# Forward pass of several attention and MLP layers over 512 tokens

A Trainium2 kernel in Tile, and a series of changes to it. Each change is traced through the code, then its result is given.

The kernel keeps features on the 128 partitions and tokens along the free dimension, and streams every weight chunk through `load`, `cut` and a unit's `body`. `cut` splits a raw chunk into a high part on ScalarE and a low part on VectorE, and `mm3` forms each product from three matmuls into a PSUM bank. Split chunks lie in 3 `wh` slots, or in `u` slots where `keep` is set, and activations lie in 67 `u` slots. Generators in `self.active` emit the side work; `free` compares counts of live tiles with `CAP`, so that a `wh` tile is written in the code only when a slot is counted free. Norms over the 1024 features sum eight squares per state and reduce them across partitions with a matmul against `onesd`.

## The inputs

The reference program's inputs, by name, type and shape:

~~~text
x: float32 [1, 512, 1024]
mem: float32 [1, 256, 1024]
norm_mix: float32 [2, 1024]
norm_mlp: float32 [2, 1024]
a_w_in: float32 [1, 1024, 2560]
a_conv: float32 [1, 3, 768]
b_w_q: float32 [1, 1024, 1024]
b_q_norm: float32 [1, 64]
b_lam: float32 [1, 4, 64]
b_subln: float32 [1, 128]
kv_norm: float32 [1024]
w_kv: float32 [1024, 1536]
k_norm: float32 [64]
mem_norm: float32 [1024]
w_mem_kv: float32 [2, 1024, 512]
mem_q_norm: float32 [2, 64]
mem_k_norm: float32 [2, 64]
w_o: float32 [2, 1024, 1024]
w_up: float32 [2, 1024, 4096]
w_down: float32 [2, 4096, 1024]
g_pre_mix_2: float32 [1, 1024]
w_in_2: float32 [1, 1024, 2560]
conv_w_2: float32 [1, 31, 1, 512]
conv_b_2: float32 [1, 512]
conv_ln_g_2: float32 [1, 512]
conv_ln_b_2: float32 [1, 512]
attn_norm_g_2: float32 [1, 8, 64]
w_out_2: float32 [1, 1024, 1024]
g_post_mix_2: float32 [1, 1024]
g_pre_ffn_2: float32 [1, 1024]
w_gate_2: float32 [1, 1024, 2816]
w_up_2: float32 [1, 1024, 2816]
w_down_2: float32 [1, 2816, 1024]
g_post_ffn_2: float32 [1, 1024]
~~~

## The kernel

This version passes the check below. Parts that the changes do not touch are left out, as marked.

~~~python
import math
from contextlib import ExitStack
import numpy as np
import concourse.bass as bass
import concourse.tile as tile
from concourse import mybir
F32 = mybir.dt.float32
F32R = mybir.dt.float32r
BF16 = mybir.dt.bfloat16
AF = mybir.ActivationFunctionType
ALU = mybir.AluOpType
AX = mybir.AxisListType
PSUM = bass.MemoryType.PSUM
P = 128
T = 512
D = 1024
KD = D // P
M = 256
EPS = 1e-6
SUBLN_EPS = 1e-5
LAM_INIT = 0.8 - 0.6 * float(np.exp(-0.3))
NEG = -1.0e30
CW = 1024
EXP_LN_SET = 6
VEC = {}
# ... lines 26 to 34 left out
NVEC = _n
CSTS = {
# ... lines 37 to 40 left out
CST = {}
# ... lines 42 to 45 left out
NCST = _n
def shape_constants():
# ... lines 48 to 71 left out
    put("cos", np.tile(co, (16, 1)))
    put("sin", np.tile(np.concatenate([-si, si]), (8, 1)))
    return {"cst" + k: np.concatenate([c[n] for n, _ in v], axis=1).astype(np.float32) for k, v in CSTS.items()}
SHUF = [8 * (r // 8 ^ 1) + r % 8 for r in range(32)]
ROT = slice(48, 80)
HEADS = list(range(16, 64)) + list(range(16)) + list(range(64, 128))
B_ORDER = (("qm",), ("kq", 0), ("v", 0), ("kq", 1), ("v", 1), ("kq", 2), ("v", 2), ("wo", (3, 0, 1)), ("wo", (2,)))
C_ORDER = (("g", 0), ("q", 0), ("v", 0), ("g", 1), ("q", 1), ("g", 2), ("g", 3), ("v", 1), ("q", 2), ("q", 3))
NSLOT = 67
KORDER = ("e0", "e1", "c0", "c1", "c2", "c3", "e2", "e3")
KFLAGS = (("Ec0", "Ec1", "conv"), (), (), ("Ec2", "Ec3"))
INFLIGHT, INB, INC, RESERVE, SLICE, BACK = 5, 5, 8, 1, 2, 1500
ROOM, FEW, UROOM = 9, 6, 12
CAP = {"u": NSLOT, "pt": 4, "wh": 3, "b": 8}
NFIRST = 112
NEVER = 1e18
LATE, MARGIN = 200, 800
class Token:
    def __init__(self, live, tag):
        self.live, self.tag = live, tag
        live[tag] += 1
    def __del__(self):
        self.live[self.tag] -= 1
class View:
    def __init__(self, ap, token=None):
        self.ap, self.token = ap, token
        self.tensor, self.shape, self.dtype, self.space = ap.tensor, ap.shape, ap.dtype, ap.space
    def __getitem__(self, i):
        return View(self.ap[i], self.token)
    def rearrange(self, *a, **k):
        return View(self.ap.rearrange(*a, **k), self.token)
    def bitcast(self, dt):
        return View(self.ap.bitcast(dt), self.token)
    def spread(self, shape):
        return View(self.ap.unsqueeze(2).to_broadcast(shape), self.token)
def bare(x):
    return x.ap if isinstance(x, View) else x
class Engine:
    def __init__(self, k, eng, kind):
        self.k, self.eng, self.kind, self.t = k, eng, kind, 0.0
    def cost(self, name, out, ins):
# ... lines 113 to 117 left out
        n = max([x.free_size() for x in [out] + ins])
        one = sum(x.free_size() == 1 for x in ins) if n > 1 else 0
        if self.kind == "act":
            return (52 if ins[0].space == PSUM else 94) + 93 * one + 0.833 * n
        if name == "reciprocal":
            return 65 + 8.3 * n
        two = name in ("tensor_copy", "tensor_scalar") and all(x.space != PSUM for x in [out] + ins)
        return 67 + 62 * one + (0.52 if two else 1.042) * n
    def __getattr__(self, name):
# ... lines 127 to 146 left out
    def __init__(self, tiles):
        self.tiles = tiles
    def __getitem__(self, i):
        a, b = i[1].start, i[1].stop
        return self.tiles[a // T][:, a % T:a % T + b - a]
class Unit:
    def __init__(self, ap, body, gain=None, before=None, keep=False):
        self.ap, self.body, self.gain, self.before, self.keep, self.last = ap, body, gain, before, keep, False
class K:
    def __init__(self, ctx, tc, a, out, stage=99):
        self.tc, self.nc, self.a, self.out, self.ctx = tc, tc.nc, a, out, ctx
        self.uid = 0
        pool = lambda name, bufs, **k: ctx.enter_context(tc.tile_pool(name=name, bufs=bufs, **k))
        self.cp = pool("cp", 1)
        self.wr = pool("wr", 3)
        self.wh = pool("wh", CAP["wh"])
        self.sm = pool("sm", 40)
        self.kp = pool("kp", 4)
        self.sp = pool("sp", NSLOT)
        self.pp = pool("pp", CAP["pt"])
        self.ps = pool("ps", CAP["b"], space=PSUM)
        self.dp = pool("dp", 1, space=bass.MemoryType.DRAM)
        self.units, self.active, self.cond, self.queue, self.flags, self.items, self.first = [], [], {}, [], set(), set(), {}
        self.ready, self.writer, self.busy, self.now, self.dma_t, self.tight, self.idle = {}, {}, {}, 0.0, 0.0, False, False
        self.bank_free = [0.0] * CAP["b"]
        self.live = {x: 0 for x in CAP}
        nc = self.nc
        self.pe, self.act, self.dve = Engine(self, nc.tensor, "pe"), Engine(self, nc.scalar, "act"), Engine(self, nc.vector, "dve")
# ... lines 175 to 177 left out
    def name(self, s):
        self.uid += 1
        return f"{s}_{self.uid}"
    def phase(self, *pools):
        if self.phase_stack is not None:
            self.phase_stack.close()
        self.phase_stack = ExitStack()
        self.fp = {n: self.phase_stack.enter_context(self.tc.tile_pool(name=n, bufs=b)) for n, b in pools}
    def tile2k(self, shape, dt, s):
        pad = [P, T] if len(shape) == 2 else [P, 2, T // 2]
        return View(self.sp.tile(shape, dt, tag="u", name=self.name(s), padded_shape=pad), Token(self.live, "u"))
    def pair(self, n=T, s="s"):
        if n <= M:
            t = self.tile2k([P, 2, n], F32R, s)
            return t[:, 0], t[:, 1]
        return self.tile2k([P, n], F32R, s + "h"), self.tile2k([P, n], F32R, s + "l")
    def tmp(self, n=T, s="t"):
        return self.tile2k([P, n], F32, s)
    def probs(self, st, g):
        if ("pT", g) not in st:
            st["pT", g] = View(self.pp.tile([P, 4, M], F32, tag="pt", name=self.name("pT")), Token(self.live, "pt"))
            st["c", g] = 0
        return st["pT", g]
    def small(self, n, s="sm"):
        return View(self.sm.tile([P, n], F32, tag="sm", name=self.name(s), padded_shape=[P, 16]))
    def bank(self, n=T, s="g"):
        b = View(self.ps.tile([P, n], F32, tag="b", name=self.name(s), padded_shape=[P, T]))
        self.live["b"] += 1
        self.busy[b.tensor.name] = self.bank_free.pop(0)
        return b
    def drop(self, *banks):
        for b in banks:
            self.live["b"] -= 1
            self.bank_free.append(self.busy[b.tensor.name])
    def v(self, name):
        o, w = VEC[name]
        return self.vec[:, o:o + w]
    def when(self, *tiles, **tags):
        return tiles, tags
    def free(self, **tags):
        least = {"u": FEW if self.tight else NSLOT, "b": 8, "pt": 1, "wh": 1}
        return all(self.live[t] + min(n, least[t]) - (RESERVE if self.idle and t == "b" and n > RESERVE else 0) <= CAP[t]
                   for t, n in tags.items())
    def at(self, tiles):
        t = 0.0
        for x in tiles:
            if callable(x):
                x = x()
                if x is None:
                    return NEVER
                if isinstance(x, float):
                    t = max(t, x)
                    continue
                if isinstance(x, (list, tuple)):
                    t = max(t, self.at(x))
                    continue
            t = max(t, self.ready.get(x.tensor.name, NEVER))
        return t
    def spawn(self, g):
        self.active.append(g)
        self.cond[g] = ((), {})
    def later(self, g, *flags):
        self.queue.append((g, flags))
    def advance(self, g):
        c = next(g, NEVER)
        if c is NEVER:
            self.active.remove(g)
            self.items.discard(g)
            del self.cond[g]
        else:
            self.cond[g] = c or ((), {})
    def step(self, late=LATE):
        self.now = max(self.now, self.pe.t)
        self.feed()
        started = NEVER
        while self.queue and len(self.items) < self.limit and self.flags.issuperset(self.queue[0][1]):
# ... lines 254 to 262 left out
            started = NEVER
            del self.first[g]
            self.queue.pop(0)
            self.items.add(g)
            self.spawn(g)
            self.advance(g)
        went, soonest = False, started
        for g in list(self.active):
# ... lines 271 to 274 left out
            if t <= self.now:
                self.advance(g)
                went = True
            else:
                soonest = min(soonest, t)
        return went, soonest
    def until(self, test, soft=False):
        n = 0
        while not test():
            self.idle = n > 0
            went, soonest = self.step()
            self.idle = False
            if not went:
                if soonest < NEVER:
                    self.now = max(self.now, soonest)
                elif soft:
                    return
                elif not self.tight:
                    self.tight = True
                    continue
            self.tight = False
            n += 1
            assert n < 3000, (self.flags, [g.__name__ for g in self.active], len(self.queue), self.live)
    def need(self, *flags):
        self.until(lambda: self.flags.issuperset(flags))
    def written(self, *tiles):
        self.until(lambda: self.at(tiles) < NEVER)
    def flag(self, f):
        self.flags.add(f)
    def add(self, ap, body, gain=None, before=None, keep=False):
        self.units.append(Unit(ap, body, gain, before, keep))
    def last_use(self):
        self.units[-1].last = True
    def feed(self):
        U = self.units
        while self.loaded < min(len(U), self.ncut + 3):
            u = U[self.loaded]
            if u.before is not None:
                u.before()
            self.raw[self.loaded] = self.load(u.ap)
            self.loaded += 1
        while self.cuts < min(self.loaded, self.unit + 3):
            g = self.cut(self.cuts)
            self.active.insert(self.cuts - self.ncut, g)
            n = -(-U[self.cuts].ap.shape[1] // T)
            self.cond[g] = ((self.raw[self.cuts],), {"u": 2 * n} if U[self.cuts].keep else {"wh": 1})
            self.cuts += 1
    def execute(self):
        self.loaded = self.cuts = self.ncut = 0
        self.raw, self.hl = {}, {}
        for self.unit, u in enumerate(self.units):
            self.until(lambda: self.unit in self.hl)
            for _ in u.body(self.hl.pop(self.unit)) or ():
                self.step(LATE + MARGIN)
            if u.last:
                self.xn = self.xnext = None
        self.until(lambda: not self.active and not self.queue)
    def high(self, to, src, scale=None):
        if scale is None:
            self.act.activation(to[0], src, AF.Copy)
        else:
            self.act.activation(to[0], src, AF.Copy, scale=scale)
    def low(self, to, src, scale=None):
        if scale is None:
            self.dve.tensor_sub(to[1], src, to[0].bitcast(F32))
        else:
            self.dve.scalar_tensor_tensor(to[1], src, scale, to[0].bitcast(F32), op0=ALU.mult, op1=ALU.subtract)
    def split(self, to, src, scale=None):
        self.high(to, src, scale)
        self.low(to, src, scale)
    def split_later(self, to, src, scale=None, f=None):
        def g(to, src):
            yield self.when(src)
            self.high(to, src, scale)
            yield self.when(to[0])
            self.low(to, src, scale)
            if f is not None:
                self.flag(f)
        self.spawn(g(to, src))
    def load(self, ap):
        n = ap.shape[1]
        raw = self.wr.tile([P, n], F32, tag="wr", name=self.name("wr"), padded_shape=[P, CW])
        self.nc.sync.dma_start(raw, ap)
        self.came(raw, n)
        return raw
    def came(self, t, n):
        self.dma_t = max(self.dma_t, self.now + 1700) + n * 1.42
        self.ready[t.tensor.name], self.writer[t.tensor.name] = self.dma_t, None
    def cut(self, c):
        raw, gain = self.raw[c], self.units[c].gain
        n = raw.shape[1]
        if self.units[c].keep:
            cols = [slice(o, min(n, o + T)) for o in range(0, n, T)]
            hl = [[self.tile2k([P, x.stop - x.start], F32R, "kw") for x in cols] for _ in range(2)]
            for i, x in enumerate(cols):
                self.high((hl[0][i],), raw[:, x])
            yield self.when(hl[0][-1])
            for i, x in enumerate(cols):
                self.low((hl[0][i], hl[1][i]), raw[:, x])
            del self.raw[c]
            self.hl[c] = Chunk(hl[0]), Chunk(hl[1])
            self.ncut += 1
            return
        t = View(self.wh.tile([P, 2, n], F32R, tag="wh", name=self.name("wh"), padded_shape=[P, 2, CW]), Token(self.live, "wh"))
        if gain is None:
            parts = [((t[:, 0], t[:, 1]), raw)]
        else:
            w = n // gain.shape[1]
            cols = [slice(j * w, (j + 1) * w) for j in range(gain.shape[1])]
            parts = [((t[:, 0, x], t[:, 1, x]), raw[:, x], gain[:, j:j + 1]) for j, x in enumerate(cols)]
        for x in parts:
            self.high(*x)
        yield self.when(t)
        for x in parts:
            self.low(*x)
        del self.raw[c]
        self.hl[c] = t[:, 0], t[:, 1]
        self.ncut += 1
    def mm3(self, ps, w, x, first, last, **kw):
        mm = self.pe.matmul
        mm(ps, w[0], x[0], start=first, stop=False, **kw)
        mm(ps, w[0], x[1], start=False, stop=False, **kw)
        mm(ps, w[1], x[0], start=False, stop=last, **kw)
    def gemm(self, ap, xs, evac, gain=None, need=(), room=0):
        def body(w):
            x = xs()
            k = len(x)
            self.until(lambda: self.free(b=1))
            ps = self.bank()
            for i in range(k):
                sl = slice(i * P, (i + 1) * P)
                self.written(*x[i])
                self.mm3(ps, (w[0][:, sl], w[1][:, sl]), x[i], i == 0, i == k - 1)
                if i % SLICE == SLICE - 1 or i == k - 1:
                    yield
            self.need(*need)
            self.until(lambda: self.free(u=room), soft=True)
            evac(ps)
            self.drop(ps)
        self.add(ap, body, gain)
    def gemm_k(self, aps, n, xs, m, evac, gain=None, need=(), room=0):
        st = {"d": 0}
        for c, ap in enumerate(aps):
            def body(w, c=c):
                x = xs()
                if c == 0:
# ... lines 421 to 431 left out
                if c == len(aps) - 1:
                    self.need(*need)
                    self.until(lambda: self.free(u=room), soft=True)
                    evac(st.pop("ps"))
            k = ap.shape[1] // n
            self.add(ap, body, None if gain is None else gain[:, c * k:(c + 1) * k])
    def gemm_v(self, aps, xs, V, keys, gain=None, need=()):
        st = {"d": 0}
        for c, ap in enumerate(aps):
            def body(w, c=c):
                x = xs()
                if c == 0:
# ... lines 444 to 446 left out
                for k in range(ap.shape[1] // M):
                    d = st["d"]
                    st["d"] += 1
                    self.written(*x[d])
                    wc = slice(k * M, (k + 1) * M)
                    for j in range(4):
                        sl = slice(j * P, (j + 1) * P)
                        self.mm3(ps[j], (x[d][0][:, sl], x[d][1][:, sl]), (w[0][:, wc], w[1][:, wc]),
                                 d == 0 and j % 2 == 0, d == len(x) - 1, skip_group_check=True)
                    yield
                if c == len(aps) - 1:
# ... lines 458 to 465 left out
            k = ap.shape[1] // M
            self.add(ap, body, None if gain is None else gain[:, c * k:(c + 1) * k])
    def neg_rstd(self, dst, m, eps, n=T, rows=P):
        t = self.tmp if n > 16 else self.small
        r0, a, b = t(n, "r0")[:rows], t(n, "ra")[:rows], t(n, "rb")[:rows]
        self.act.activation(a, m, AF.Ln, bias=self.eps[eps][:rows] if eps else 0.0)
        self.act.activation(r0, a, AF.Exp, scale=-0.5)
        self.act.activation(a, r0, AF.Square, scale=math.sqrt(0.5))
        yield self.when(a)
        self.dve.scalar_tensor_tensor(b, m, float(eps), a, op0=ALU.add, op1=ALU.mult)
        self.dve.scalar_tensor_tensor(dst, b, -1.5, r0, op0=ALU.add, op1=ALU.mult)
    def mul_neg(self, dst, src, nr):
        self.dve.scalar_tensor_tensor(dst, src, -1.0, nr, op0=ALU.mult, op1=ALU.mult)
    def sum_begin(self):
        self.sum = {"n": 0, "all": True}
    def sum_add(self, src, st=None):
        sq = self.tmp(src.shape[1], "sq")
        self.act.activation(sq, src, AF.Square)
        def g(sq, st):
            yield self.when(sq)
            st["n"] += 1
            if st["n"] == 1:
                st["acc"] = sq
            elif st["n"] < KD or st["all"]:
                self.dve.tensor_add(st["acc"], st["acc"], sq)
                if st["n"] == KD - 1:
                    st["most"] = st["acc"]
            if st["n"] == KD:
                st["last"] = st["acc"] if st["all"] else sq
        self.spawn(g(sq, st or self.sum))
    def norm_end(self, f, heads=False, tokens=False):
        mm = self.pe.matmul
        st = self.sum
        yield self.when(lambda: [st["last"]] if "last" in st else None, b=RESERVE + 1 + tokens)
        acc = st["last"]
        ms = self.bank(s="ms")
        mm(ms, self.onesd, acc, start=True, stop=True)
        if tokens:
            mt = self.bank(4, "mt")
            for i in range(4):
                mm(mt[:, i:i + 1], acc[:, i * P:(i + 1) * P], self.onesd[:, 0:1], start=True, stop=True)
        del acc
        st.clear()
        yield self.when(ms)
        yield from self.neg_rstd(self.nr, ms, EPS)
        self.flag(f)
        if heads:
            self.dve.tensor_scalar(self.eb, ms, EPS, EPS, op0=ALU.add, op1=ALU.mult)
        self.drop(ms)
        if tokens:
            self.dve.tensor_scalar(self.ebt, mt, EPS, EPS, op0=ALU.add, op1=ALU.mult)
            yield from self.neg_rstd(self.tr, mt, EPS, 4)
            self.dve.tensor_scalar(self.tr, self.tr, -1.0, None, op0=ALU.mult)
            self.drop(mt)
            self.flag(f + "t")
    def fetch(self, d):
# ... lines 522 to 527 left out
    def store(self, d):
        def g(x):
            yield self.when(x)
            if self.leaving.get(d) is x:
                self.nc.sync.dma_start(self.xd[d], x.ap)
                del self.leaving[d]
        self.leaving[d] = self.x.pop(d)
        self.spawn(g(self.leaving[d]))
    def norm_input(self, src, gain=None):
        o = self.pair(s="xn")
        def g(src):
            yield self.when(src)
            self.high(o, src, gain)
            self.sum_add(src)
            yield self.when(o[0])
            self.low(o, src, gain)
        self.spawn(g(src))
        return o
    def run(self, stage):
        nc, a, cp = self.nc, self.a, self.cp
        self.vec = cp.tile([P, NVEC], F32, name="vec")
        self.eps = {}
        for e in (EPS, SUBLN_EPS):
            t = cp.tile([P, 1], F32, name=f"eps{len(self.eps)}")
            nc.vector.memset(t, e)
            self.eps[e] = t
        fill = lambda name, val: (lambda t: (nc.vector.memset(t, val), t)[1])(cp.tile([P, P], F32, name=name))
        self.onesd, self.onesh, self.onesc = fill("onesd", 1.0 / D), fill("onesh", 1.0 / P), fill("onesc", 1.0 / T)
        self.nr = cp.tile([P, T], F32, name="nr")
        self.eb = cp.tile([P, T], F32, name="eb")
        self.tr = cp.tile([P, 4], F32, name="tr")
        self.ebt = View(cp.tile([P, 4], F32, name="ebt"))
        self.cst = cp.tile([P, NCST], F32, name="cst")
        self.x, self.leaving, self.limit = {}, {}, INFLIGHT
        self.xd = [self.dp.tile([P, T], F32, name=f"xd{d}") for d in range(KD)]
# ... lines 563 to 581 left out
    def set_table(self):
        nc = self.nc
        nc.scalar.add_instruction(mybir.InstLoadActFuncSet(
            act_func_set_id=EXP_LN_SET, name=nc.get_next_instruction_name(), engine=mybir.EngineType.Activation))
    def consts(self, which):
        n = sum(w for _, w in CSTS[which])
        t = self.fp["cst"].tile([P, n], F32, name="cst" + which)
# ... lines 589 to 594 left out
    def const(self, pool, name, dt, src):
        t = pool.tile(list(src.shape), dt, name=name)
        self.dve.tensor_copy(t, src)
        return t
    def c(self, name):
        o, w = CST[name]
        return self.cst[:, o:o + w]
    def plan_mem(self, first):
# ... lines 603 to 629 left out
        def evac(ps):
            mr = View(self.cp.tile([P, 4], F32, name="mr"))
            self.until(lambda: self.free(b=1))
            pr = self.bank(2, "mms")
            for i in range(2):
                self.pe.matmul(pr[:, i:i + 1], st["acc"][:, i * P:(i + 1) * P], self.onesd[:, 0:1], start=True, stop=True)
            self.mem = [([self.pair(M, "kT") for _ in range(2)], self.tmp(s="mv")) for _ in range(2)]
            def rest():
                yield self.when(pr)
                yield from self.neg_rstd(mr[:, 0:2], pr, EPS, 2)
                self.drop(pr)
                self.dve.tensor_scalar(mr[:, 2:4], mr[:, 0:2], -1.0, None, op0=ALU.mult)
                self.dve.tensor_scalar(mr[:, 0:2], mr[:, 0:2], 0.125, None, op0=ALU.mult)
                yield self.when(mr)
                for l in range(2):
                    for i in range(2):
                        self.spawn(self.mem_keys(l, i, ps[2 * l + i], mr, self.mem[l][0], self.mem[l][1][:, i * M:(i + 1) * M]))
            st.clear()
            self.spawn(rest())
        for d in range(KD):
            def body(w, d=d):
                if d == 0:
                    self.until(lambda: self.free(b=4))
# ... lines 653 to 690 left out
    def gained(self, st, key, ps, gain):
        vg, sq = self.tmp(s="vg"), self.tmp(s="hsq")
        self.act.activation(vg, ps, AF.Copy, scale=gain)
        self.act.activation(sq, ps, AF.Square)
        st[key], st["s" + key] = vg, sq
# ... lines 696 to 831 left out
    def mem_queries(self, l, E):
        qd = {}
        def queries(t):
            def evac(ps):
                r = qd[f"r{t}"] = View(self.kp.tile([P, 8, 2], F32, tag="rq", name=self.name("rq")))
                own = {}
                self.gained(own, "q", ps, self.v(f"mem_q{l}"))
                self.spawn(self.q_norm(own.pop("sq"), r, 0))
                self.spawn(self.half(own, "q", qd, f"m{t}", f"qm{l}{t}"))
                E[6 + t] = self.pair(s="mo")
                st = {}
                for i in range(4):
                    self.later(self.mem_item(t, i, l, qd, st, E[6 + t], f"mo{l}{t}"), f"qm{l}{t}", f"mem{l}0", f"mem{l}1")
            return evac
        return [queries(t) for t in range(2)]
    def plan_a(self):
        nc, a, w = self.nc, self.a, self.a["a_w_in"]
        E = {}
        xs = lambda: self.xn
        st = [{} for _ in range(6)]
        def ec(i):
            def f(ps):
                cs = st[i]["cs"] = self.tmp(s="cs")
                self.dve.tensor_mul(cs, self.nr, self.nr)
                self.dve.tensor_mul(cs, ps, cs)
            return f
# ... lines 858 to 868 left out
        def eb(i):
            def f(ps):
                y = st[i].pop("y")
                self.dve.tensor_mul(y, ps, y)
                E[i] = self.pair(s="E")
                self.split_later(E[i], y)
            return f
# ... lines 876 to 888 left out
        def rest():
            nc.sync.dma_start(self.vec[:, NFIRST:], a["vec"][:, NFIRST:])
            nc.sync.dma_start(self.cst, a["cst"])
            self.came(self.cst, NCST + NVEC)
# ... lines 893 to 901 left out
        for c in range(5):
            def body(wt, c=c):
                if c == 0:
                    box["ps"] = [self.bank(s="k") for _ in range(4)]
# ... lines 906 to 930 left out
        def evac(d):
            def f(ps):
                if d == 0:
                    self.sum_begin()
                    self.xnext = []
                self.dve.tensor_add(self.x[d], self.x[d], ps)
                self.xnext.append(self.norm_input(self.x[d], self.v("norm_mlp0")[:, d:d + 1]))
                if d == KD - 1:
                    E.clear()
                    self.xn, self.xnext = self.xnext, None
                    self.spawn(self.norm_end("nm0"))
            return f
        def Es():
            self.need("mo00", "mo01")
            return [E[i] for i in (6, 7, 0, 1, 2, 3, 4, 5)]
# ... lines 946 to 951 left out
            def evac(ps):
                t = self.tmp(s="u")
                self.mul_neg(t, ps, self.nr)
                self.dve.scalar_tensor_tensor(t, t, 0.0, t, op0=ALU.max, op1=ALU.mult)
                us[c, i] = self.pair(s="us")
                self.split_later(us[c, i], t)
            return evac
        def down(c, d):
            def evac(ps):
                self.dve.tensor_add(self.x[d], self.x[d], ps)
                if d == KD - 1:
                    for i in range(8):
                        del us[c, i]
                if c < 3:
                    return
                if d == 0:
                    self.sum_begin()
                    self.xnext = []
                self.xnext.append(self.norm_input(self.x[d], None if gain is None else gain[:, d:d + 1]))
                self.store(d)
                if d == KD - 1:
                    self.xn, self.xnext = self.xnext, None
                    self.spawn(self.norm_end(f, **kw))
            return evac
# ... lines 976 to 982 left out
    def plan_b(self):
# ... lines 984 to 988 left out
        def begin():
# ... lines 990 to 1005 left out
            self.coef = self.cp.tile([P, 2], F32, name="coef")
# ... lines 1007 to 1009 left out
            self.gsub = self.cp.tile([P, 1], F32, name="gsub")
            self.dve.tensor_scalar(self.gsub, self.v("b_subln"), 1.0 - LAM_INIT, None, op0=ALU.mult)
        def kq(i):
# ... lines 1013 to 1020 left out
            def queries(ps):
                r = qk[i]["r"] = View(self.kp.tile([P, 8, 2], F32, tag="rq", name=self.name("rq")))
# ... lines 1023 to 1031 left out
            for w, evac, gain in ((a[f"w_k{i}"], keys, gkv), (a[f"w_q{i}"], queries, gq)):
                self.gemm_k([w[c] for c in range(2)], M, xs, 2, evac, gain, need=("nB",), room=UROOM)
        def wo(w, tiles, last):
            flags = [f"E{2 * i + b}" if i < 3 else f"mo1{b}" for i in tiles for b in range(2)]
            k = 2 * len(tiles)
            cols = P if k == 6 else CW // k
            for c in range(D // cols):
                def body(wt, c=c):
                    ahead = range(c * cols // P, min(KD, (c + 2) * cols // P))
                    if self.free(u=len(ahead) + 2 * ROOM):
# ... lines 1042 to 1083 left out
                def queries(ps):
                    begin()
                    for t in range(2):
                        qm[t](ps[t])
                        self.drop(ps[t])
# ... lines 1089 to 1181 left out
    def plan_c(self):
# ... lines 1183 to 1186 left out
        def begin():
# ... lines 1188 to 1196 left out
            self.nones = self.fp["cst"].tile([P, P], F32R, name="nones")
# ... lines 1198 to 1200 left out
        def gate(i):
            def eg(ps):
# ... lines 1203 to 1205 left out
                def g():
                    yield self.when(t)
                    s = ys["s", i] = self.tmp(s="sg")
                    self.act.activation(s, t, AF.Abs)
                    self.act.activation(s, s, AF.Exp, scale=-1.0)
                    self.act.activation(s, s, AF.Ln, bias=1.0)
                    yield self.when(s)
                    self.dve.scalar_tensor_tensor(s, t, 0.0, s, op0=ALU.max, op1=ALU.add)
                    yield self.when(s)
                    self.act.activation(s, s, AF.Exp, scale=-1.0)
                    self.flag(f"sg{i}")
# ... lines 1217 to 1220 left out
                def g():
                    yield self.when(glu, lambda: ys["s", i] if f"sg{i}" in self.flags else None)
                    self.dve.tensor_mul(glu, glu, ys.pop(("s", i)))
                    yield from self.conv(i, glu, ys)
# ... lines 1225 to 1240 left out
                for b in range(2):
                    st = {"S": {}, "A": {}}
                    for j in (3, 2, 1, 0):
                        self.later(self.stick_item(i, b, j, qk[i], V, st, out, E))
            self.gemm(w[8 + i], xs, eq, need=("nC",))
            self.gemm(w[12 + i], xs, ek)
        def values(n):
            w = a[f"w_in_v{n}"]
            self.gemm_v([w[c] for c in range(2)], xs, V, (2 * n, 2 * n + 1), need=("nCt",))
        for seq in C_ORDER:
            {"g": gate, "q": qkv, "v": values}[seq[0]](*seq[1:])
        self.last_use()
        yt, banks, kept, sums = {}, {}, {}, [{"n": 0, "all": False} for _ in range(2)]
        half = [slice(0, M), slice(M, T)]
        def evac(h, d, ps):
            if h == 0:
                yt[d] = self.tmp(s="yo")
            self.sum_add(ps, sums[h])
            self.act.activation(yt[d][:, half[h]], ps, AF.Copy, scale=self.v("g_post_mix")[:, d:d + 1])
            if d == KD - 1:
                if h == 1:
                    E.clear()
                self.spawn(self.post_half(h, sums[h], yt, self.v("g_pre_ffn"), "np"))
        def part(k, h, w, o):
            x = E[KORDER[k]]
            self.written(*x)
            for i in range(4):
                wc = slice(o + i * P, o + (i + 1) * P)
                self.mm3(banks[h, i // 2][:, i % 2 * M:(i % 2 + 1) * M], (w[0][:, wc], w[1][:, wc]),
                         (x[0][:, half[h]], x[1][:, half[h]]), k == 0 and i % 2 == 0, k == KD - 1, skip_group_check=True)
                if i % 2:
                    yield
        def four(h):
            for i in range(4):
                evac(h, i, banks[h, i // 2][:, i % 2 * M:(i % 2 + 1) * M])
                if i % 2:
                    self.drop(banks.pop((h, i // 2)))
        def one(h, d, w):
            self.until(lambda: self.free(b=1))
            ps = self.bank(M)
            for k in range(KD):
                x = E[KORDER[k]]
                sl = slice(k * P, (k + 1) * P)
                self.mm3(ps, (w[0][:, sl], w[1][:, sl]), (x[0][:, half[h]], x[1][:, half[h]]), k == 0, k == KD - 1)
                if k % 4 == 3:
                    yield
            evac(h, d, ps)
            self.drop(ps)
        for c in range(4):
            def body(w, c=c):
                self.need(*KFLAGS[c])
                if c == 0:
                    self.until(lambda: self.free(b=4))
                    banks.update({(h, p): self.bank(s="k") for h in range(2) for p in range(2)})
                for k in range(2):
                    for h in range(2 if 2 * c + k < KD - 1 else 1):
                        yield from part(2 * c + k, h, w, k * T)
                if c == 3:
                    kept[0] = w
                    four(0)
            self.add(a["w_out_k"][c], body)
        for d in range(4, KD):
            def body(w, d=d):
                if d == 4:
                    for i in range(KD):
# ... lines 1306 to 1358 left out
    def stick_item(self, i, b, j, qk, V, st, out, E):
        skip = dict(skip_group_check=True)
        S, A = st["S"], st["A"]
# ... lines 1362 to 1400 left out
        if j > 0:
            return
        yield self.when(lambda: [x for j2 in range(4) for x in (A[j2], V[i, j2])] if len(A) == 4 and (i, 3) in V else None, b=RESERVE + 1)
        po = self.bank(s="spv")
        for j2 in range(4):
            self.pe.matmul(po[:, j2 * P:], V[i, j2], A.pop(j2), start=j2 == 0, stop=j2 == 3)
        V["n", i] = V.get(("n", i), 0) + 1
        if V["n", i] == 2:
            for j2 in range(4):
                del V[i, j2]
        yield self.when(po)
        if "sq" not in out:
# ... lines 1413 to 1418 left out
        if out["n"] < 2:
            return
        yield self.when(sq, b=RESERVE + 1)
        p2 = self.bank(s="sms")
        self.pe.matmul(p2, self.c("bd64"), sq, start=True, stop=True)
        yield self.when(p2)
        nf = self.tmp(s="nf")
# ... lines 1426 to 1430 left out
    def norm_half(self, st, dst):
        yield self.when(lambda: [st["most"]] if "most" in st else None, b=RESERVE + 1)
        ms = self.bank(M, "ms")
        self.pe.matmul(ms, self.onesd, st["most"], start=True, stop=False)
        yield self.when(lambda: [st["last"]] if "last" in st else None, b=RESERVE)
        self.pe.matmul(ms, self.onesd, st["last"], start=False, stop=True)
        st.clear()
        yield self.when(ms)
        yield from self.neg_rstd(dst, ms, EPS, M)
        self.drop(ms)
    def post_half(self, h, st, ys, then, f):
        nc = self.nc
        cols = slice(h * M, (h + 1) * M)
        nr = self.tmp(M, "nh")
        yield from self.norm_half(st, nr)
        yield self.when(nr)
        st, before = {"n": 0, "all": False}, None
        if h == 0:
            self.xnext = []
        for d in range(KD):
            if self.dve.t > self.now + BACK:
                yield self.when(lambda: self.dve.t - BACK)
            x, y = self.x[d][:, cols], ys[d][:, cols]
            self.dve.tensor_mul(y, y, nr)
            self.dve.tensor_sub(x, x, y)
            if h == 1:
                del ys[d]
            if then is None:
                nc.sync.dma_start(self.out[d * P:(d + 1) * P, cols], x.ap)
# ... lines 1460 to 1464 left out
            self.sum_add(x, st)
            if before is not None:
                self.low(*before)
                self.flag(f"xn{h}{d - 1}")
            before = (o, x, gain)
            if h == 1:
                self.store(d)
        if then is None:
            return
        self.low(*before)
        self.flag(f"xn{h}{KD - 1}")
        self.xn = self.xnext
        del o, before, x, y
        yield from self.norm_half(st, self.nr[:, cols])
        self.flag(f"nf{h}")
    def plan_swiglu(self):
        nc, a = self.nc, self.a
        xs = lambda: self.xn
        us, g, yt = {}, {}, {}
        def eg(f):
            def evac(ps):
                g[f] = self.tmp(s="g")
                self.mul_neg(g[f], ps, self.nr)
                self.act.activation(g[f], g[f], AF.Silu)
            return evac
        def eu(f):
            def evac(ps):
                t = self.tmp(s="u")
                self.mul_neg(t, ps, self.nr)
                self.dve.tensor_mul(t, t, g.pop(f))
                us[f] = self.pair(s="us")
                self.split_later(us[f], t)
            return evac
        half = [slice(0, M), slice(M, T)]
        banks, chunks = {}, []
        def part(h, c, w):
            for k in range(2):
                d = 2 * c + k
                self.need(f"xn{h}{d}")
                x = [z[:, half[h]] for z in self.xnext[d]]
                for i in range(4):
                    wc = slice(k * T + i * P, k * T + (i + 1) * P)
                    self.mm3(banks[h, i // 2][:, i % 2 * M:(i % 2 + 1) * M], (w[0][:, wc], w[1][:, wc]), x,
                             d == 0 and i % 2 == 0, d == KD - 1, skip_group_check=True)
                    if i % 2:
                        yield
        def four(h):
            self.need(f"nf{h}")
            c = half[h]
            for f in range(2):
                if h == 0:
                    g[f], us[f] = self.tmp(s="g"), self.pair(s="us")
                t = self.tmp(M, "u")
                pg, pu = (banks[h, f][:, i * M:(i + 1) * M] for i in range(2))
                self.mul_neg(g[f][:, c], pg, self.nr[:, c])
                self.act.activation(g[f][:, c], g[f][:, c], AF.Silu)
                self.mul_neg(t, pu, self.nr[:, c])
                self.drop(banks.pop((h, f)))
                self.dve.tensor_mul(t, t, g[f][:, c])
                self.split_later([z[:, c] for z in us[f]], t, f=f"us{h}{f}")
                if h == 1:
                    del g[f]
        for c in range(4):
            def body(w, c=c):
                if c == 0:
                    self.until(lambda: self.free(b=4))
                    banks.update({(h, p): self.bank(s="k") for h in range(2) for p in range(2)})
                chunks.append(w)
                yield from part(0, c, w)
                if c == 3:
                    four(0)
                    for i in range(4):
                        yield from part(1, i, chunks.pop(0))
                    four(1)
            self.add(a["w_gu0"][c], body, keep=c >= 2)
        last, sums = {}, [{"n": 0, "all": False} for _ in range(2)]
        def down(c, d):
            def evac(ps):
                if c == 0:
                    yt[d] = self.tmp(s="f")
                    self.act.activation(yt[d], ps, AF.Copy)
                else:
                    self.dve.tensor_add(yt[d], yt[d], ps)
            return evac
        def end(h, d, w, fs):
            self.until(lambda: self.free(b=1))
            ps = self.bank(M)
            for i, f in enumerate(fs):
                sl = slice(i * P, (i + 1) * P)
                x = us[f]
                self.written(*x)
                self.mm3(ps, (w[0][:, sl], w[1][:, sl]), (x[0][:, half[h]], x[1][:, half[h]]), i == 0, i == len(fs) - 1)
                if i % 3 == 2:
                    yield
            if h == 0 and d == 0:
                self.set_table()
            y = yt[d][:, half[h]]
            self.dve.tensor_add(y, y, ps)
            self.drop(ps)
            self.sum_add(y, sums[h])
            self.act.activation(y, y, AF.Copy, scale=self.v("g_post_ffn")[:, d:d + 1])
            if d == KD - 1:
                self.spawn(self.post_half(h, sums[h], yt, None, "ne"))
        f0 = 0
        for c, kf in enumerate((8, 8, 6)):
# ... lines 1570 to 1577 left out
            for d in range(KD):
                if c < 2:
                    def values(c=c, fs=fs):
                        if c == 0:
                            self.need(*(f"us{h}{f}" for h in range(2) for f in range(2)))
                        return [us[f] for f in fs]
                    def evac(ps, c=c, d=d, fs=fs, put=down(c, d)):
                        put(ps)
                        if d == KD - 1:
                            for f in fs:
                                del us[f]
                    self.gemm(a[f"w_down_2{c}"][d], values, evac)
                    continue
                def body(w, d=d, fs=fs):
                    if d == 0:
                        for i in range(KD):
# ... lines 1594 to 1601 left out
def fm(w, k=8):
    r, c = w.shape
    g = r // (k * P)
    a = w.reshape(g, k, P, c // P, P).transpose(0, 3, 2, 1, 4)
    return np.ascontiguousarray(a.reshape(g * (c // P), P, k * P))
def tm(w):
    r, c = w.shape
    k = CW // c
    return np.ascontiguousarray(w.reshape(r // (k * P), k, P, c).transpose(0, 2, 1, 3).reshape(-1, P, CW))
def col(g):
    return g.reshape(-1, P).T
def twice(g):
    return np.concatenate([g, g]).reshape(P, 1)
def arrays(i):
    v = np.zeros((P, NVEC), np.float32)
    def put(name, x):
        o, w = VEC[name]
        v[:, o:o + w] = x
# ... lines 1620 to 1672 left out
def build(nc, shapes, stage=99):
    args = {n: nc.dram_tensor(f"in_{n}", s, F32, kind="ExternalInput").ap() for n, s in shapes.items()}
    out = nc.dram_tensor("out_0", (D, T), F32, kind="ExternalOutput").ap()
    with tile.TileContext(nc) as tc, ExitStack() as ctx:
        K(ctx, tc, args, out, stage)
# ... lines 1678 to 1686 left out
~~~

## The check

Each version is built for the chip and then run in the instruction-level simulator with its race detector on. The run must end, and the outputs must be finite and agree with the reference within bounds. A version can fail by a data race (a PSUM bank conflict among them), a semaphore race, a deadlock, NaN or inf, wrong values, a read of memory that it has not written, or a refusal by the build. The simulator fills memory that was never written with NaN and refuses most reads of bytes that still belong to an earlier tile. Tile gives a tile its slot at its first write; tiles of one tag take their slots in the order in which the code first writes them, while other ready work may be reordered; a deadlock over slots is found when the kernel is built.

## Change 1, to the kernel above

~~~diff
--- before.py
+++ after.py
@@ -82,7 +82,7 @@
 KFLAGS = (("Ec0", "Ec1", "conv"), (), (), ("Ec2", "Ec3"))
 INFLIGHT, INB, INC, RESERVE, SLICE, BACK = 5, 5, 8, 1, 2, 1500
 ROOM, FEW, UROOM = 9, 6, 12
-CAP = {"u": NSLOT, "pt": 4, "wh": 3, "b": 8}
+CAP = {"u": NSLOT, "pt": 4, "b": 8}
 NFIRST = 112
 NEVER = 1e18
 LATE, MARGIN = 200, 800
@@ -159,7 +159,7 @@
         pool = lambda name, bufs, **k: ctx.enter_context(tc.tile_pool(name=name, bufs=bufs, **k))
         self.cp = pool("cp", 1)
         self.wr = pool("wr", 3)
-        self.wh = pool("wh", CAP["wh"])
+        self.wh = pool("wh", 3)
         self.sm = pool("sm", 40)
         self.kp = pool("kp", 4)
         self.sp = pool("sp", NSLOT)
@@ -215,7 +215,7 @@
     def when(self, *tiles, **tags):
         return tiles, tags
     def free(self, **tags):
-        least = {"u": FEW if self.tight else NSLOT, "b": 8, "pt": 1, "wh": 1}
+        least = {"u": FEW if self.tight else NSLOT, "b": 8, "pt": 1}
         return all(self.live[t] + min(n, least[t]) - (RESERVE if self.idle and t == "b" and n > RESERVE else 0) <= CAP[t]
                    for t, n in tags.items())
     def at(self, tiles):
@@ -317,7 +317,7 @@
             g = self.cut(self.cuts)
             self.active.insert(self.cuts - self.ncut, g)
             n = -(-U[self.cuts].ap.shape[1] // T)
-            self.cond[g] = ((self.raw[self.cuts],), {"u": 2 * n} if U[self.cuts].keep else {"wh": 1})
+            self.cond[g] = ((self.raw[self.cuts],), {"u": 2 * n} if U[self.cuts].keep else {})
             self.cuts += 1
     def execute(self):
         self.loaded = self.cuts = self.ncut = 0
@@ -375,7 +375,7 @@
             self.hl[c] = Chunk(hl[0]), Chunk(hl[1])
             self.ncut += 1
             return
-        t = View(self.wh.tile([P, 2, n], F32R, tag="wh", name=self.name("wh"), padded_shape=[P, 2, CW]), Token(self.live, "wh"))
+        t = self.wh.tile([P, 2, n], F32R, tag="wh", name=self.name("wh"), padded_shape=[P, 2, CW])
         if gain is None:
             parts = [((t[:, 0], t[:, 1]), raw)]
         else:
@@ -477,7 +477,7 @@
     def mul_neg(self, dst, src, nr):
         self.dve.scalar_tensor_tensor(dst, src, -1.0, nr, op0=ALU.mult, op1=ALU.mult)
     def sum_begin(self):
-        self.sum = {"n": 0, "all": True}
+        self.sum = {"n": 0}
     def sum_add(self, src, st=None):
         sq = self.tmp(src.shape[1], "sq")
         self.act.activation(sq, src, AF.Square)
@@ -486,25 +486,31 @@
             st["n"] += 1
             if st["n"] == 1:
                 st["acc"] = sq
-            elif st["n"] < KD or st["all"]:
+            elif st["n"] < KD:
                 self.dve.tensor_add(st["acc"], st["acc"], sq)
                 if st["n"] == KD - 1:
                     st["most"] = st["acc"]
-            if st["n"] == KD:
-                st["last"] = st["acc"] if st["all"] else sq
+            else:
+                st["last"] = sq
         self.spawn(g(sq, st or self.sum))
     def norm_end(self, f, heads=False, tokens=False):
         mm = self.pe.matmul
         st = self.sum
-        yield self.when(lambda: [st["last"]] if "last" in st else None, b=RESERVE + 1 + tokens)
-        acc = st["last"]
+        yield self.when(lambda: [st["most"]] if "most" in st else None, b=RESERVE + 1 + tokens)
+        acc = st["most"]
         ms = self.bank(s="ms")
-        mm(ms, self.onesd, acc, start=True, stop=True)
         if tokens:
             mt = self.bank(4, "mt")
+        mm(ms, self.onesd, acc, start=True, stop=False)
+        yield self.when(lambda: [st["last"]] if "last" in st else None, b=RESERVE)
+        last = st["last"]
+        mm(ms, self.onesd, last, start=False, stop=True)
+        if tokens:
             for i in range(4):
-                mm(mt[:, i:i + 1], acc[:, i * P:(i + 1) * P], self.onesd[:, 0:1], start=True, stop=True)
-        del acc
+                sl = slice(i * P, (i + 1) * P)
+                mm(mt[:, i:i + 1], acc[:, sl], self.onesd[:, 0:1], start=True, stop=False)
+                mm(mt[:, i:i + 1], last[:, sl], self.onesd[:, 0:1], start=False, stop=True)
+        del acc, last
         st.clear()
         yield self.when(ms)
         yield from self.neg_rstd(self.nr, ms, EPS)
@@ -1250,7 +1256,7 @@
         for seq in C_ORDER:
             {"g": gate, "q": qkv, "v": values}[seq[0]](*seq[1:])
         self.last_use()
-        yt, banks, kept, sums = {}, {}, {}, [{"n": 0, "all": False} for _ in range(2)]
+        yt, banks, kept, sums = {}, {}, {}, [{"n": 0}, {"n": 0}]
         half = [slice(0, M), slice(M, T)]
         def evac(h, d, ps):
             if h == 0:
@@ -1444,7 +1450,7 @@
         nr = self.tmp(M, "nh")
         yield from self.norm_half(st, nr)
         yield self.when(nr)
-        st, before = {"n": 0, "all": False}, None
+        st, before = {"n": 0}, None
         if h == 0:
             self.xnext = []
         for d in range(KD):
@@ -1536,8 +1542,8 @@
                     for i in range(4):
                         yield from part(1, i, chunks.pop(0))
                     four(1)
-            self.add(a["w_gu0"][c], body, keep=c >= 2)
-        last, sums = {}, [{"n": 0, "all": False} for _ in range(2)]
+            self.add(a["w_gu0"][c], body, keep=c == 3)
+        last, sums = {}, [{"n": 0}, {"n": 0}]
         def down(c, d):
             def evac(ps):
                 if c == 0:
~~~

The change drops the token count for `wh` tiles, makes `norm_end` sum `most` and `last` in PSUM with no `all` key, and keeps only chunk 3 of `w_gu0` in `u` slots. Two things are to be checked: whether every `wh` tile that `cut` writes can get a slot while `chunks` holds earlier ones, and whether `st["most"]` and `st["last"]` together count each square once.

`feed` starts a `cut` for every loaded unit below `self.unit + 3`. With the condition `{}`, a `cut` that is not kept writes its tile as soon as its raw chunk is in. Pool `wh` has 3 slots. Under `keep=c == 3`, chunks 0, 1 and 2 take all three, and `chunks` holds each until `part(1, i, chunks.pop(0))` reads it in chunk 3's body.

At `self.unit` equal to chunk 2, the limit admits the unit after chunk 3. Its `self.high` stands in the code before `part(1, 0, ...)` and asks for a fourth slot. A slot returns only after the `part(1, ...)` matmuls, and those need the `xn1` operands, whose high parts come from ScalarE. The kernel runs under `tc.manual_schedule()`, so each engine issues its instructions in the order written, and once ScalarE stands at the waiting copy, the high parts that come behind it in the code are not written. The circle is slot, matmul, ScalarE, slot; the unread raw chunk also keeps its `wr` slot, so loading stops.

The sums hold: `most` has seven squares and `last` the eighth. The build finds no way to place the fourth `wh` tile.

Verdict: it deadlocks.

Result: the version deadlocked.

~~~text
DeadlockException: Deadlock detected!
Tile wh_2062_11646 (needed by I-11647, InstActivation from kernel.py::130) is waiting for a slot of tag 'wh' of pool 'wh' (bufs=3); all of that tag's slots are held by wh_2000_11292, wh_2005_11327, wh_2048_11562.
Tile wr_2067_11671 (needed by I-11672, InstDMACopy from kernel.py::357) is waiting for a slot of tag 'wr' of pool 'wr' (bufs=3); all of that tag's slots are held by wr_2008_11353, wr_2060_11634, wr_2063_11656.
If the tiles on a line above must be live at the same time, raise bufs= for their tag or give some of them another tag.
  line 1689, in kernel: build(nc, {k: v.shape for k, v in arrs.items()})
  line 1682, in build: with tile.TileContext(nc) as tc, ExitStack() as ctx:
~~~

## Change 2, to the kernel above

~~~diff
--- before.py
+++ after.py
@@ -496,15 +496,21 @@
     def norm_end(self, f, heads=False, tokens=False):
         mm = self.pe.matmul
         st = self.sum
-        yield self.when(lambda: [st["last"]] if "last" in st else None, b=RESERVE + 1 + tokens)
-        acc = st["last"]
+        yield self.when(lambda: [st["most"]] if "most" in st else None, b=RESERVE + 1 + tokens)
+        acc = st["most"]
         ms = self.bank(s="ms")
-        mm(ms, self.onesd, acc, start=True, stop=True)
         if tokens:
             mt = self.bank(4, "mt")
+        mm(ms, self.onesd, acc, start=True, stop=False)
+        yield self.when(lambda: [st["last"]] if "last" in st else None, b=RESERVE)
+        last = st["last"]
+        mm(ms, self.onesd, last, start=False, stop=True)
+        if tokens:
             for i in range(4):
-                mm(mt[:, i:i + 1], acc[:, i * P:(i + 1) * P], self.onesd[:, 0:1], start=True, stop=True)
-        del acc
+                sl = slice(i * P, (i + 1) * P)
+                mm(mt[:, i:i + 1], acc[:, sl], self.onesd[:, 0:1], start=True, stop=False)
+                mm(mt[:, i:i + 1], last[:, sl], self.onesd[:, 0:1], start=False, stop=True)
+        del acc, last
         st.clear()
         yield self.when(ms)
         yield from self.neg_rstd(self.nr, ms, EPS)
~~~

The change makes `norm_end` start its matmul on `st["most"]` and finish it with `st["last"]`, leaving `sum_begin` and `sum_add` as they are. Two things are to be checked: whether `st["most"]` and `st["last"]`, as `sum_add` fills them for the state from `sum_begin`, together count each square once, and whether each column of `mt` completes its sum before the next `start=True` in that bank.

`sum_begin` still sets `"all": True`. In `sum_add`, the first square becomes `st["acc"]` and later ones are added into it. At `n` equal to 7, `st["most"] = st["acc"]` stores a reference to that tile, not a copy. At `n` equal to 8, `or st["all"]` sends the eighth square through `tensor_add` into the same tile, and `st["last"] = st["acc"] if st["all"] else sq` stores it again. `most` and `last` are therefore one tile.

The new `norm_end` adds both into `ms`. The second matmul brings all eight squares, and the first has brought seven or eight already, depending on whether it is emitted before the last add. `ms` holds 15 or 16 squares where 8 belong.

Each `mt` column runs its two matmuls before the next column's `start=True`. By the Trainium skill's PSUM page such a start clears the bank's written bits, not its data, so every column does complete. It completes with sixteen squares, since both operands are the finished tile. `neg_rstd` then gives scales too small by about the square root of two, and the outputs are wrong.

Verdict: it gives wrong values.

Result: the version gave wrong values.

~~~text
output 0 (1, 512, 1024): relative error 1.109e+00 (under 2e-2 is asked for); farthest at (0, 285, 426): 219.26214599609375 for -69.57381439208984
~~~

## Change 3, to the kernel above

~~~diff
--- before.py
+++ after.py
@@ -82,7 +82,7 @@
 KFLAGS = (("Ec0", "Ec1", "conv"), (), (), ("Ec2", "Ec3"))
 INFLIGHT, INB, INC, RESERVE, SLICE, BACK = 5, 5, 8, 1, 2, 1500
 ROOM, FEW, UROOM = 9, 6, 12
-CAP = {"u": NSLOT, "pt": 4, "wh": 3, "b": 8}
+CAP = {"u": NSLOT, "pt": 4, "b": 8}
 NFIRST = 112
 NEVER = 1e18
 LATE, MARGIN = 200, 800
@@ -159,7 +159,7 @@
         pool = lambda name, bufs, **k: ctx.enter_context(tc.tile_pool(name=name, bufs=bufs, **k))
         self.cp = pool("cp", 1)
         self.wr = pool("wr", 3)
-        self.wh = pool("wh", CAP["wh"])
+        self.wh = pool("wh", 3)
         self.sm = pool("sm", 40)
         self.kp = pool("kp", 4)
         self.sp = pool("sp", NSLOT)
@@ -215,7 +215,7 @@
     def when(self, *tiles, **tags):
         return tiles, tags
     def free(self, **tags):
-        least = {"u": FEW if self.tight else NSLOT, "b": 8, "pt": 1, "wh": 1}
+        least = {"u": FEW if self.tight else NSLOT, "b": 8, "pt": 1}
         return all(self.live[t] + min(n, least[t]) - (RESERVE if self.idle and t == "b" and n > RESERVE else 0) <= CAP[t]
                    for t, n in tags.items())
     def at(self, tiles):
@@ -317,7 +317,7 @@
             g = self.cut(self.cuts)
             self.active.insert(self.cuts - self.ncut, g)
             n = -(-U[self.cuts].ap.shape[1] // T)
-            self.cond[g] = ((self.raw[self.cuts],), {"u": 2 * n} if U[self.cuts].keep else {"wh": 1})
+            self.cond[g] = ((self.raw[self.cuts],), {"u": 2 * n} if U[self.cuts].keep else {})
             self.cuts += 1
     def execute(self):
         self.loaded = self.cuts = self.ncut = 0
@@ -375,7 +375,7 @@
             self.hl[c] = Chunk(hl[0]), Chunk(hl[1])
             self.ncut += 1
             return
-        t = View(self.wh.tile([P, 2, n], F32R, tag="wh", name=self.name("wh"), padded_shape=[P, 2, CW]), Token(self.live, "wh"))
+        t = self.wh.tile([P, 2, n], F32R, tag="wh", name=self.name("wh"), padded_shape=[P, 2, CW])
         if gain is None:
             parts = [((t[:, 0], t[:, 1]), raw)]
         else:
@@ -477,7 +477,7 @@
     def mul_neg(self, dst, src, nr):
         self.dve.scalar_tensor_tensor(dst, src, -1.0, nr, op0=ALU.mult, op1=ALU.mult)
     def sum_begin(self):
-        self.sum = {"n": 0, "all": True}
+        self.sum = {"n": 0}
     def sum_add(self, src, st=None):
         sq = self.tmp(src.shape[1], "sq")
         self.act.activation(sq, src, AF.Square)
@@ -486,25 +486,31 @@
             st["n"] += 1
             if st["n"] == 1:
                 st["acc"] = sq
-            elif st["n"] < KD or st["all"]:
+            elif st["n"] < KD:
                 self.dve.tensor_add(st["acc"], st["acc"], sq)
                 if st["n"] == KD - 1:
                     st["most"] = st["acc"]
-            if st["n"] == KD:
-                st["last"] = st["acc"] if st["all"] else sq
+            else:
+                st["last"] = sq
         self.spawn(g(sq, st or self.sum))
     def norm_end(self, f, heads=False, tokens=False):
         mm = self.pe.matmul
         st = self.sum
-        yield self.when(lambda: [st["last"]] if "last" in st else None, b=RESERVE + 1 + tokens)
-        acc = st["last"]
+        yield self.when(lambda: [st["most"]] if "most" in st else None, b=RESERVE + 1 + tokens)
+        acc = st["most"]
         ms = self.bank(s="ms")
-        mm(ms, self.onesd, acc, start=True, stop=True)
         if tokens:
             mt = self.bank(4, "mt")
+        mm(ms, self.onesd, acc, start=True, stop=False)
+        yield self.when(lambda: [st["last"]] if "last" in st else None, b=RESERVE)
+        last = st["last"]
+        mm(ms, self.onesd, last, start=False, stop=True)
+        if tokens:
             for i in range(4):
-                mm(mt[:, i:i + 1], acc[:, i * P:(i + 1) * P], self.onesd[:, 0:1], start=True, stop=True)
-        del acc
+                sl = slice(i * P, (i + 1) * P)
+                mm(mt[:, i:i + 1], acc[:, sl], self.onesd[:, 0:1], start=True, stop=False)
+                mm(mt[:, i:i + 1], last[:, sl], self.onesd[:, 0:1], start=False, stop=True)
+        del acc, last
         st.clear()
         yield self.when(ms)
         yield from self.neg_rstd(self.nr, ms, EPS)
@@ -1250,7 +1256,7 @@
         for seq in C_ORDER:
             {"g": gate, "q": qkv, "v": values}[seq[0]](*seq[1:])
         self.last_use()
-        yt, banks, kept, sums = {}, {}, {}, [{"n": 0, "all": False} for _ in range(2)]
+        yt, banks, kept, sums = {}, {}, {}, [{"n": 0}, {"n": 0}]
         half = [slice(0, M), slice(M, T)]
         def evac(h, d, ps):
             if h == 0:
~~~

The change drops the token count for `wh` tiles and makes `norm_end` sum `most` and `last` in PSUM, with `keep=c >= 2` left in place. Two things are to be checked: whether every `wh` tile that `cut` writes can get a slot while `chunks` holds two of them, and whether `norm_end` can hold `ms` and `mt` until `st["last"]` arrives without stopping its producers.

Pool `wh` has 3 slots, and the condition of a `cut` that is not kept is now `{}`. With `keep=c >= 2`, chunks 0 and 1 hold two slots until `part(1, i, chunks.pop(0))` reads them in chunk 3's body. At `self.unit` equal to chunk 2, the limit `self.unit + 3` admits the first unit after chunk 3. Its tile takes the third slot and is read only by its own body, after chunk 3's.

At `self.unit` equal to chunk 3, the second unit after it is admitted. Its `self.high` is coded before `part(1, 0, ...)` and needs a fourth slot. Freeing chunk 0 takes the `part(1, ...)` matmuls; these need `xn1` operands whose high parts ScalarE writes; ScalarE, held to the order of the code by `tc.manual_schedule()`, stands at the copy without a slot. The circle is closed, and raw chunks pile up in the three `wr` slots behind it.

`norm_end` is no obstacle: outside an idle step it starts with `RESERVE + 1 + tokens` banks counted free and takes `1 + tokens`, and the generators in `norm_input` and `sum_add` that make the squares ask for no bank. The build stops at the `wh` tile.

Verdict: it deadlocks.

Result: the version deadlocked.

~~~text
DeadlockException: Deadlock detected!
Tile wh_2072_11700 (needed by I-11701, InstActivation from kernel.py::130) is waiting for a slot of tag 'wh' of pool 'wh' (bufs=3); all of that tag's slots are held by wh_2000_11292, wh_2005_11327, wh_2065_11651.
Tile wr_2079_11739 (needed by I-11740, InstDMACopy from kernel.py::357) is waiting for a slot of tag 'wr' of pool 'wr' (bufs=3); all of that tag's slots are held by wr_2064_11647, wr_2066_11661, wr_2070_11676.
If the tiles on a line above must be live at the same time, raise bufs= for their tag or give some of them another tag.
  line 1689, in kernel: build(nc, {k: v.shape for k, v in arrs.items()})
  line 1682, in build: with tile.TileContext(nc) as tc, ExitStack() as ctx:
~~~

## Change 4, to the kernel above

~~~diff
--- before.py
+++ after.py
@@ -477,7 +477,7 @@
     def mul_neg(self, dst, src, nr):
         self.dve.scalar_tensor_tensor(dst, src, -1.0, nr, op0=ALU.mult, op1=ALU.mult)
     def sum_begin(self):
-        self.sum = {"n": 0, "all": True}
+        self.sum = {"n": 0}
     def sum_add(self, src, st=None):
         sq = self.tmp(src.shape[1], "sq")
         self.act.activation(sq, src, AF.Square)
@@ -486,25 +486,31 @@
             st["n"] += 1
             if st["n"] == 1:
                 st["acc"] = sq
-            elif st["n"] < KD or st["all"]:
+            elif st["n"] < KD:
                 self.dve.tensor_add(st["acc"], st["acc"], sq)
                 if st["n"] == KD - 1:
                     st["most"] = st["acc"]
-            if st["n"] == KD:
-                st["last"] = st["acc"] if st["all"] else sq
+            else:
+                st["last"] = sq
         self.spawn(g(sq, st or self.sum))
     def norm_end(self, f, heads=False, tokens=False):
         mm = self.pe.matmul
         st = self.sum
-        yield self.when(lambda: [st["last"]] if "last" in st else None, b=RESERVE + 1 + tokens)
-        acc = st["last"]
+        yield self.when(lambda: [st["most"]] if "most" in st else None, b=RESERVE + 1 + tokens)
+        acc = st["most"]
         ms = self.bank(s="ms")
-        mm(ms, self.onesd, acc, start=True, stop=True)
         if tokens:
             mt = self.bank(4, "mt")
+        mm(ms, self.onesd, acc, start=True, stop=False)
+        yield self.when(lambda: [st["last"]] if "last" in st else None, b=RESERVE)
+        last = st["last"]
+        mm(ms, self.onesd, last, start=False, stop=True)
+        if tokens:
             for i in range(4):
-                mm(mt[:, i:i + 1], acc[:, i * P:(i + 1) * P], self.onesd[:, 0:1], start=True, stop=True)
-        del acc
+                sl = slice(i * P, (i + 1) * P)
+                mm(mt[:, i:i + 1], acc[:, sl], self.onesd[:, 0:1], start=True, stop=False)
+                mm(mt[:, i:i + 1], last[:, sl], self.onesd[:, 0:1], start=False, stop=True)
+        del acc, last
         st.clear()
         yield self.when(ms)
         yield from self.neg_rstd(self.nr, ms, EPS)
@@ -1250,7 +1256,7 @@
         for seq in C_ORDER:
             {"g": gate, "q": qkv, "v": values}[seq[0]](*seq[1:])
         self.last_use()
-        yt, banks, kept, sums = {}, {}, {}, [{"n": 0, "all": False} for _ in range(2)]
+        yt, banks, kept, sums = {}, {}, {}, [{"n": 0}, {"n": 0}]
         half = [slice(0, M), slice(M, T)]
         def evac(h, d, ps):
             if h == 0:
@@ -1536,8 +1542,8 @@
                     for i in range(4):
                         yield from part(1, i, chunks.pop(0))
                     four(1)
-            self.add(a["w_gu0"][c], body, keep=c >= 2)
-        last, sums = {}, [{"n": 0, "all": False} for _ in range(2)]
+            self.add(a["w_gu0"][c], body, keep=c == 3)
+        last, sums = {}, [{"n": 0}, {"n": 0}]
         def down(c, d):
             def evac(ps):
                 if c == 0:
~~~

The change removes `all` from `sum_add`, makes `norm_end` sum `most` and `last` in PSUM, and keeps only chunk 3 of `w_gu0` in `u` slots. Two things are to be checked: whether `cut` waits for a free `wh` slot, and gets one, while `chunks` holds three `wh` tiles, and whether `st["most"]` and `st["last"]` together count each square once in `ms` and `mt`.

A `cut` that is not kept starts under `{"wh": 1}`, that is when `self.live["wh"] + 1 <= 3`; its `Token` leaves the count when the last `View` of the tile goes. Chunks 0, 1 and 2 now fill the three slots. Chunk 3 asks for four `u` slots instead, where the kernel above asks for eight for chunks 2 and 3, so its body starts without a `wh` slot. There `part(1, i, chunks.pop(0))` is the last holder of each of chunks 0, 1 and 2: when `part(1, 0, ...)` ends, the count falls to 2, and the next `cut` is written after the reads that free its slot. Four `wh` tiles are never asked for at once.

`KD` is 8. The first square is `acc`, the second to seventh are added to it, and at seven it becomes `most`. The eighth goes to `else` as `last` and is never added to `acc`. `ms` takes `most` with `start=True` and `last` with `start=False`, so seven and one. While `norm_end` waits for `last` it holds its banks, but the generators in `norm_input` and `sum_add` that make the squares ask for no bank. Each `mt` column finishes its pair before the next start, which by the Trainium skill's PSUM page clears bits and not data. The `all` key left in `post_half` is read by neither `sum_add` nor `norm_half`.

Verdict: it passes the check.

Result: the version passed the check.

## Change 5, on top of change 4

~~~diff
--- before.py
+++ after.py
@@ -1450,7 +1450,7 @@
         nr = self.tmp(M, "nh")
         yield from self.norm_half(st, nr)
         yield self.when(nr)
-        st, before = {"n": 0, "all": False}, None
+        st, before = {"n": 0}, None
         if h == 0:
             self.xnext = []
         for d in range(KD):
@@ -1542,7 +1542,7 @@
                     for i in range(4):
                         yield from part(1, i, chunks.pop(0))
                     four(1)
-            self.add(a["w_gu0"][c], body, keep=c == 3)
+            self.add(a["w_gu0"][c], body, keep=c >= 2)
         last, sums = {}, [{"n": 0}, {"n": 0}]
         def down(c, d):
             def evac(ps):
~~~

The change removes the `all` key from the state in `post_half` and again keeps chunks 2 and 3 of `w_gu0` in `u` slots. Two things are to be checked: whether the `u` slots suffice for both kept chunks beside the other tiles live in `plan_swiglu`, and whether `sum_add` and `norm_half` need nothing but `n` in the state that `post_half` passes.

A chunk of `w_gu0` has 1024 columns, so `feed` computes `n` as 2 and asks for `2 * n`, four `u` slots; chunks 2 and 3 together take 8 of the 67. Beside them the printed lines hold eight `xnext` pairs in 16 slots, at most eight `x` tiles, eight `ys` tiles that `post_half` deletes one by one, and two `g` tiles with two `us` pairs in 6. That is 46, which leaves 21 for squares and the few temporaries of `neg_rstd` and `post_half`. The kept `cut` also waits until `free` counts its four slots, and the kernel above, which passes, keeps the same two chunks in `u` slots. In `wh`, chunks 0 and 1 hold two slots, the third serves the next unit, and a further `cut` waits under `{"wh": 1}`.

In the version it starts from, `sum_add` reads and writes only `n`, `acc`, `most` and `last`, and `norm_half` reads only `most` and `last`. The state `{"n": 0}` is not empty, so it is true in `st or self.sum` and stays the one used. Each half's `post_half` builds its own, and its eight squares give seven in `most` and one in `last`.

Verdict: it passes the check.

Result: the version passed the check.

## Change 6, on top of change 5

~~~diff
--- before.py
+++ after.py
@@ -159,7 +159,7 @@
         pool = lambda name, bufs, **k: ctx.enter_context(tc.tile_pool(name=name, bufs=bufs, **k))
         self.cp = pool("cp", 1)
         self.wr = pool("wr", 3)
-        self.wh = pool("wh", CAP["wh"])
+        self.wh = pool("wh", 3)
         self.sm = pool("sm", 40)
         self.kp = pool("kp", 4)
         self.sp = pool("sp", NSLOT)
@@ -1542,7 +1542,7 @@
                     for i in range(4):
                         yield from part(1, i, chunks.pop(0))
                     four(1)
-            self.add(a["w_gu0"][c], body, keep=c >= 2)
+            self.add(a["w_gu0"][c], body, keep=c == 3)
         last, sums = {}, [{"n": 0}, {"n": 0}]
         def down(c, d):
             def evac(ps):
~~~

The change writes the `wh` pool's buffer count as the literal 3 and keeps only chunk 3 of `w_gu0` in `u` slots, so chunk 2 goes to `wh`. Two things are to be checked: whether chunks 0 to 2 can all sit in `wh` until `part(1, ...)` reads them without blocking a needed `cut`, and whether the pool's slot count equals `CAP["wh"]`.

With `keep=c == 3`, chunks 0, 1 and 2 each become a `wh` tile with a `Token`. When all three are held, `self.live["wh"]` is 3 and the next `cut`, under `{"wh": 1}`, fails `3 + 1 <= 3` and is not emitted. Nothing needed before `part(1, 0, ...)` is such a `cut`: chunk 3 is kept and asks `free` for four `u` slots, and its body pops the earlier chunks itself. Once `part(1, 0, ...)` is exhausted, no `View` of chunk 0 remains, the count is 2, and the following unit's first write comes in the code after chunk 0's last matmul. Chunks 1 and 2 then go the same way, so the units behind get their slots in turn.

The pool is made by `pool("wh", 3)`, and `CAP` still has `"wh": 3`, the number that `free` compares against. `cut` still wraps the tile as `View(..., Token(self.live, "wh"))`, and slices made by `__getitem__` carry the same token. The count that admits a write and the slots behind it are therefore both three.

Verdict: it passes the check.

Result: the version passed the check.
